# Chunked, paced loading of the layer-norm rows, with a rescheduled first-layer mixer: deferred high-half copy, new hop table, earlier score masking

A Trainium2 kernel in raw Bass, reviewed for correctness before it was run.

## The reference

~~~python
import math
import jax
import jax.numpy as jnp
from jax import lax
import numpy as np
D_MODEL = 2048
BATCH = 1
SEQ = 256
DEPTH = 2
SB_WIDTH = D_MODEL // 2
SB_HEAD_DIM = 128
SB_HEADS = SB_WIDTH // SB_HEAD_DIM
QBLOCK = 128
RW_WIDTH = D_MODEL - SB_WIDTH
RW_HEAD_DIM = 64
RW_HEADS = RW_WIDTH // RW_HEAD_DIM
RW_DECAY_LORA = 64
RW_A_LORA = 64
RW_V_LORA = 32
RW_GATE_LORA = 160
RW_LNX_EPS = 64e-5
RW_KK_EPS = 1e-12
GDN_K_HEADS = 16
GDN_V_HEADS = 32
GDN_HEAD_DIM = 128
GDN_KEY_WIDTH = GDN_K_HEADS * GDN_HEAD_DIM
GDN_VAL_WIDTH = GDN_V_HEADS * GDN_HEAD_DIM
GDN_CONV_CH = 2 * GDN_KEY_WIDTH + GDN_VAL_WIDTH
GDN_CONV = 4
GDN_CHUNK = 64
GDN_NORM_EPS = 1e-6
GDN_QK_EPS = 1e-6
D_FF = 4 * D_MODEL
DN_ALPHA = (2 * DEPTH) ** 0.25
DN_BETA = (8 * DEPTH) ** -0.25
LN_EPS = 1e-5
N_EVEN = (DEPTH + 1) // 2
N_ODD = DEPTH // 2
EV_A_COLS = 3 * SB_WIDTH
EV_B_COLS = 3 * RW_WIDTH + RW_DECAY_LORA + RW_A_LORA + RW_GATE_LORA
EV_IN = EV_A_COLS + EV_B_COLS
OD_IN = GDN_CONV_CH + GDN_VAL_WIDTH + 2 * GDN_V_HEADS
kernel_name = 'hybrid_sb_rwkv7_gdn_deepnorm_trunk'
def split_cols(x, sizes):
    return jnp.split(x, [int(i) for i in np.cumsum(sizes)[:-1]], axis=-1)
def to_heads(t, head_dim):
    return t.reshape(t.shape[:-1] + (t.shape[-1] // head_dim, head_dim))
def layer_norm(x, g, b):
    xf = x.astype(jnp.float32)
    mu = jnp.mean(xf, axis=-1, keepdims=True)
    var = jnp.mean(jnp.square(xf - mu), axis=-1, keepdims=True)
    return ((xf - mu) * lax.rsqrt(var + LN_EPS) * g + b).astype(x.dtype)
def l2_normalize(x, eps):
    return x * lax.rsqrt(jnp.sum(x * x, axis=-1, keepdims=True) + eps)
def token_shift(p):
    return jnp.pad(p, ((0, 0), (1, 0), (0, 0)))[:, :-1]
def causal_dwconv(x, w):
    return lax.conv_general_dilated(
        x, w[:, None, :].astype(x.dtype), window_strides=(1,),
        padding=[(w.shape[0] - 1, 0)], dimension_numbers=('NWC', 'WIO', 'NWC'),
        feature_group_count=x.shape[-1])
def stick_breaking_attention(q, k, v):
    bsz, t_len, h, d = q.shape
    nb = t_len // QBLOCK
    qb = q.astype(jnp.float32).reshape(bsz, nb, QBLOCK, h, d).transpose(1, 0, 3, 2, 4)
    kf = k.astype(jnp.float32).transpose(0, 2, 1, 3)
    vf = v.astype(jnp.float32).transpose(0, 2, 1, 3)
    key_pos = jnp.arange(t_len)
    def one_block(args):
        q_blk, start = args
        z = jnp.einsum('bhqd,bhsd->bhqs', q_blk, kf) * (d ** -0.5)
        mask = key_pos[None, :] < (start + jnp.arange(QBLOCK))[:, None]
        log_keep = jnp.where(mask, jax.nn.log_sigmoid(-z), 0.0)
        log_a = z + lax.cumsum(log_keep, axis=3, reverse=True)
        a = jnp.exp(jnp.where(mask, log_a, -jnp.inf))
        return jnp.einsum('bhqs,bhsd->bhqd', a, vf)
    o = lax.map(one_block, (qb, jnp.arange(nb) * QBLOCK))
    return o.transpose(1, 0, 3, 2, 4).reshape(bsz, t_len, h * d)
def rwkv7_scan(r, decay, k, v, kk, a):
    bsz, _, h, n = r.shape
    def step(S, inp):
        r_t, w_t, k_t, v_t, kk_t, a_t = inp
        s_kk = jnp.einsum('bhij,bhj->bhi', S, kk_t)
        S = (S * w_t[:, :, None, :] - s_kk[..., None] * (kk_t * a_t)[:, :, None, :]
             + v_t[..., None] * k_t[:, :, None, :])
        return S, jnp.einsum('bhij,bhj->bhi', S, r_t)
    xs = tuple(jnp.moveaxis(t, 1, 0) for t in (r, decay, k, v, kk, a))
    _, y = lax.scan(step, jnp.zeros((bsz, h, n, n), jnp.float32), xs)
    return jnp.moveaxis(y, 0, 1)
def rwkv7_group(pb, mu, w0, w_up, a0, a_up, g_up, k_k, k_a, r_k, lnx_g, lnx_b,
                v_first, v0, v_up):
    pf = pb.astype(jnp.float32)
    xs = pf + (token_shift(pf) - pf) * mu
    sizes = [RW_WIDTH] * 3 + [RW_DECAY_LORA, RW_A_LORA, RW_GATE_LORA]
    if v_first is not None:
        sizes = sizes + [RW_V_LORA]
    parts = split_cols(xs, sizes)
    r, k, v, w_lo, a_lo, g_lo = parts[:6]
    if v_first is None:
        v_first = v
    else:
        v = v + (v_first - v) * jax.nn.sigmoid(v0 + parts[6] @ v_up)
    w_log = -jax.nn.softplus(-(w0 + jnp.tanh(w_lo) @ w_up)) - 0.5
    decay = jnp.exp(-jnp.exp(w_log))
    a = jax.nn.sigmoid(a0 + a_lo @ a_up)
    g = jax.nn.sigmoid(g_lo) @ g_up
    kk = l2_normalize(to_heads(k * k_k, RW_HEAD_DIM), RW_KK_EPS)
    k = k * (1.0 + (a - 1.0) * k_a)
    rh, kh, vh = (to_heads(t, RW_HEAD_DIM) for t in (r, k, v))
    y = rwkv7_scan(rh, to_heads(decay, RW_HEAD_DIM), kh, vh, kk, to_heads(a, RW_HEAD_DIM))
    mu_y = jnp.mean(y, axis=-1, keepdims=True)
    var_y = jnp.mean(jnp.square(y - mu_y), axis=-1, keepdims=True)
    y = ((y - mu_y) * lax.rsqrt(var_y + RW_LNX_EPS)).reshape(pb.shape[:2] + (RW_WIDTH,))
    y = y * lnx_g + lnx_b
    bonus = jnp.sum(rh * kh * r_k, axis=-1, keepdims=True) * vh
    return (y + bonus.reshape(y.shape)) * g, v_first
def gated_delta_rule_chunked(q, k, v, g, beta):
    bsz, t_len, h, dk = q.shape
    dv = v.shape[-1]
    n_chunks = t_len // GDN_CHUNK
    def to_chunks(t):
        t = t.reshape((bsz, n_chunks, GDN_CHUNK, h) + t.shape[3:])
        return jnp.moveaxis(t, 3, 1)
    q, k, v, g, beta = (to_chunks(t) for t in (q, k, v, g, beta))
    gc = jnp.cumsum(g, axis=-1)
    pos = jnp.arange(GDN_CHUNK)
    lower = pos[:, None] >= pos[None, :]
    strict = pos[:, None] > pos[None, :]
    decay = jnp.exp(jnp.where(lower, gc[..., :, None] - gc[..., None, :], -jnp.inf))
    k_beta = k * beta[..., None]
    kkt = jnp.einsum('bhncd,bhnsd->bhncs', k_beta, k) * decay
    tri = jnp.where(strict, kkt, 0.0) + jnp.eye(GDN_CHUNK, dtype=kkt.dtype)
    rhs = jnp.concatenate([v * beta[..., None], k_beta * jnp.exp(gc)[..., None]], axis=-1)
    sol = lax.linalg.triangular_solve(tri, rhs, left_side=True, lower=True, unit_diagonal=True)
    u, w = sol[..., :dv], sol[..., dv:]
    attn = jnp.where(lower, jnp.einsum('bhncd,bhnsd->bhncs', q, k) * decay, 0.0)
    def step(S, inp):
        q_c, k_c, u_c, w_c, gc_c, attn_c = inp
        v_new = u_c - jnp.einsum('bhcd,bhde->bhce', w_c, S)
        o_c = (jnp.einsum('bhcd,bhde->bhce', q_c * jnp.exp(gc_c)[..., None], S)
               + jnp.einsum('bhcs,bhse->bhce', attn_c, v_new))
        g_last = gc_c[..., -1:]
        S = S * jnp.exp(g_last)[..., None] + jnp.einsum(
            'bhcd,bhce->bhde', k_c * jnp.exp(g_last - gc_c)[..., None], v_new)
        return S, o_c
    xs = tuple(jnp.moveaxis(t, 2, 0) for t in (q, k, u, w, gc, attn))
    _, o = lax.scan(step, jnp.zeros((bsz, h, dk, dv), jnp.float32), xs)
    return o.transpose(1, 0, 3, 2, 4).reshape(bsz, t_len, h, dv)
def gated_deltanet(p, conv_w, a_log, dt_bias, norm_w):
    bsz, t_len, _ = p.shape
    qkv, z, b, a = split_cols(p, [GDN_CONV_CH, GDN_VAL_WIDTH, GDN_V_HEADS, GDN_V_HEADS])
    qkv = jax.nn.silu(causal_dwconv(qkv, conv_w)).astype(jnp.float32)
    q, k, v = split_cols(qkv, [GDN_KEY_WIDTH, GDN_KEY_WIDTH, GDN_VAL_WIDTH])
    rep = GDN_V_HEADS // GDN_K_HEADS
    q = jnp.repeat(l2_normalize(to_heads(q, GDN_HEAD_DIM), GDN_QK_EPS), rep, axis=2) * (GDN_HEAD_DIM ** -0.5)
    k = jnp.repeat(l2_normalize(to_heads(k, GDN_HEAD_DIM), GDN_QK_EPS), rep, axis=2)
    v = to_heads(v, GDN_HEAD_DIM)
    beta = jax.nn.sigmoid(b.astype(jnp.float32))
    g = -jnp.exp(a_log.astype(jnp.float32)) * jax.nn.softplus(a.astype(jnp.float32) + dt_bias)
    o = gated_delta_rule_chunked(q, k, v, g, beta)
    o = o * lax.rsqrt(jnp.mean(o * o, axis=-1, keepdims=True) + GDN_NORM_EPS) * norm_w
    o = o * jax.nn.silu(to_heads(z.astype(jnp.float32), GDN_HEAD_DIM))
    return o.reshape(bsz, t_len, GDN_VAL_WIDTH)
def sq_relu_mlp(x, w1, w2):
    return jnp.square(jax.nn.relu(x @ w1)) @ w2
def setup_inputs(seed: int = 0) -> dict:
    key = jax.random.key(seed)
    keys = iter(jax.random.split(key, 40))
    f32 = jnp.float32
    def normal(shape, scale):
        return jax.random.normal(next(keys), shape, f32) * scale
    def uniform(shape, lo, hi):
        return jax.random.uniform(next(keys), shape, f32, lo, hi)
    E, O, L = N_EVEN, N_ODD, DEPTH
    EV = max(N_EVEN - 1, 0)
    dt = jnp.exp(uniform((O, GDN_V_HEADS), math.log(1e-3), math.log(1e-1)))
    return {
        'x': normal((BATCH, SEQ, D_MODEL), 1.0),
        'ev_w_in': normal((E, D_MODEL, EV_IN), D_MODEL ** -0.5),
        'ev_shift': uniform((E, EV_B_COLS), 0.0, 1.0),
        'ev_w0': uniform((E, RW_WIDTH), -6.5, -1.5),
        'ev_w_up': normal((E, RW_DECAY_LORA, RW_WIDTH), RW_DECAY_LORA ** -0.5),
        'ev_a0': normal((E, RW_WIDTH), 0.1),
        'ev_a_up': normal((E, RW_A_LORA, RW_WIDTH), RW_A_LORA ** -0.5),
        'ev_g_up': normal((E, RW_GATE_LORA, RW_WIDTH), RW_GATE_LORA ** -0.5),
        'ev_k_k': 0.85 + normal((E, RW_WIDTH), 0.02),
        'ev_k_a': 1.0 + normal((E, RW_WIDTH), 0.02),
        'ev_r_k': normal((E, RW_HEADS, RW_HEAD_DIM), 0.1),
        'ev_lnx_g': 1.0 + normal((E, RW_WIDTH), 0.02),
        'ev_lnx_b': normal((E, RW_WIDTH), 0.02),
        'vres_w_down': normal((EV, D_MODEL, RW_V_LORA), D_MODEL ** -0.5),
        'vres_shift': uniform((EV, RW_V_LORA), 0.0, 1.0),
        'vres_v0': 1.0 + normal((EV, RW_WIDTH), 0.1),
        'vres_v_up': normal((EV, RW_V_LORA, RW_WIDTH), RW_V_LORA ** -0.5),
        'ev_w_out': normal((E, SB_WIDTH + RW_WIDTH, D_MODEL), (SB_WIDTH + RW_WIDTH) ** -0.5 * DN_BETA),
        'od_w_in': normal((O, D_MODEL, OD_IN), D_MODEL ** -0.5),
        'od_conv': normal((O, GDN_CONV, GDN_CONV_CH), GDN_CONV ** -0.5),
        'od_a_log': jnp.log(uniform((O, GDN_V_HEADS), 1.0, 16.0)),
        'od_dt_bias': dt + jnp.log(-jnp.expm1(-dt)),
        'od_norm_w': 1.0 + normal((O, GDN_HEAD_DIM), 0.02),
        'od_w_out': normal((O, GDN_VAL_WIDTH, D_MODEL), GDN_VAL_WIDTH ** -0.5 * DN_BETA),
        'ln1_g': 1.0 + normal((L, D_MODEL), 0.02),
        'ln1_b': normal((L, D_MODEL), 0.02),
        'mlp_w1': normal((L, D_MODEL, D_FF), D_MODEL ** -0.5),
        'mlp_w2': normal((L, D_FF, D_MODEL), D_FF ** -0.5 * DN_BETA),
        'ln2_g': 1.0 + normal((L, D_MODEL), 0.02),
        'ln2_b': normal((L, D_MODEL), 0.02),
    }
def reference(x, ev_w_in, ev_shift, ev_w0, ev_w_up, ev_a0, ev_a_up, ev_g_up, ev_k_k,
              ev_k_a, ev_r_k, ev_lnx_g, ev_lnx_b, vres_w_down, vres_shift, vres_v0,
              vres_v_up, ev_w_out, od_w_in, od_conv, od_a_log, od_dt_bias, od_norm_w,
              od_w_out, ln1_g, ln1_b, mlp_w1, mlp_w2, ln2_g, ln2_b):
    v_first = None
    for layer in range(DEPTH):
        if layer % 2 == 0:
            e = layer // 2
            if e == 0:
                w_in, mu, v0, v_up = ev_w_in[0], ev_shift[0], None, None
            else:
                w_in = jnp.concatenate([ev_w_in[e], vres_w_down[e - 1]], axis=1)
                mu = jnp.concatenate([ev_shift[e], vres_shift[e - 1]])
                v0, v_up = vres_v0[e - 1], vres_v_up[e - 1]
            p = x @ w_in
            sb_q, sb_k, sb_v = split_cols(p[..., :EV_A_COLS], [SB_WIDTH] * 3)
            o_sb = stick_breaking_attention(to_heads(sb_q, SB_HEAD_DIM),
                                            to_heads(sb_k, SB_HEAD_DIM),
                                            to_heads(sb_v, SB_HEAD_DIM))
            o_rw, v_first = rwkv7_group(p[..., EV_A_COLS:], mu, ev_w0[e], ev_w_up[e], ev_a0[e],
                                        ev_a_up[e], ev_g_up[e], ev_k_k[e], ev_k_a[e], ev_r_k[e],
                                        ev_lnx_g[e], ev_lnx_b[e], v_first, v0, v_up)
            h = jnp.concatenate([o_sb, o_rw], axis=-1).astype(x.dtype) @ ev_w_out[e]
        else:
            o = layer // 2
            h = gated_deltanet(x @ od_w_in[o], od_conv[o], od_a_log[o], od_dt_bias[o],
                               od_norm_w[o]).astype(x.dtype) @ od_w_out[o]
        x = layer_norm(DN_ALPHA * x + h.astype(x.dtype), ln1_g[layer], ln1_b[layer])
        x = layer_norm(DN_ALPHA * x + sq_relu_mlp(x, mlp_w1[layer], mlp_w2[layer]).astype(x.dtype),
                       ln2_g[layer], ln2_b[layer])
    return x
_drawn_inputs = setup_inputs
def setup_inputs(seed=0):
    import zlib
    import numpy as np
    out = dict(_drawn_inputs(seed))
    spreads = {}
    factors = {'ev_w_up': 8.0,
     'ev_a0': 8.0,
     'ev_k_k': 8.0,
     'ev_k_a': 8.0,
     'ev_lnx_g': 8.0,
     'ev_lnx_b': 8.0,
     'od_norm_w': 8.0}
    for name, (base, spread) in spreads.items():
        noise = np.random.default_rng([zlib.crc32(name.encode()), seed]).standard_normal(out[name].shape)
        drawn = base * np.exp(spread * noise) if base else spread * noise
        out[name] = jnp.asarray(drawn.astype(out[name].dtype))
    for name, factor in factors.items():
        out[name] = (out[name] * factor).astype(out[name].dtype)
    return out
~~~

## The kernel before

This version passed the check below.

Parts that the change does not touch are left out, as marked.

~~~python
from contextlib import ExitStack
import concourse.bass as bass
from concourse import mybir
F32 = mybir.dt.float32
F32R = mybir.dt.float32r
ALU = mybir.AluOpType
ACT = mybir.ActivationFunctionType
P = 128
D = 2048
T = 256
KT = D // P
TT = T // P
UK = 2
UNITS = KT // UK
RING = 4
LAND = 4
WIDE = 512
NARROW = 384
GROUPS = 8
FF = 4 * D
FG = FF // D
ALPHA = 4.0 ** 0.25
LN_EPS = 1e-5
LNX_EPS = 64e-5
KK_EPS = 1e-12
SB_SCALE = 128.0 ** -0.5
LEAD = 2
P_GROUPS0 = 1
P_OUT0 = P_GROUPS0 + 2 * GROUPS
P_MLP0 = P_OUT0 + 4
P_L1 = P_MLP0 + 8 * FG
P_OUT1A = P_L1 + 3 * 5
P_L1B = P_OUT1A + 4
P_OUT1B = P_L1B + 3 * 3
P_MLP1 = P_OUT1B + 4
PANELS = P_MLP1 + 8 * FG
B_OUT0 = P_OUT0
B_MLP0 = B_OUT0 + 8
B_L1 = B_MLP0 + 8 * FG
B_OUT1A = B_L1 + 3 * 5
B_L1B = B_OUT1A + 4
B_OUT1B = B_L1B + 3 * 3
B_MLP1 = B_OUT1B + 8
HOPS0 = (3, 3, 1, 2, 2, 1) + 20 * (1,)
HOPS0Z = HOPS0[:-1] + (4,)
HOPS_LORA = 16 * (1,)
HOPS1S = (3, 3, 3, 3, 3, 2, 3) + 14 * (1,) + (3, 2, 3, 3, 3)
HOPS1W = HOPS1S[:21] + (3, 2, 2, 2, 3, 2)
HOPS_SOLO = 12 * (4,)
HOPS_GATES = 8 * (2,) + (5,) + 9 * (3,)
HOPS_X = 8 * (1,)
X_PIECES = ((0, 1), (1, 2), (2, 4), (4, 6), (6, 8))
HOPS_MLP = 64 * (1,)
HOPS_E = 2 * (1,) + 31 * (2,)
HOPS_G = 2 * (1,) + HOPS_GATES[1:]
HC = 64
QUADS = ((0, 0), (1, 1), (0, 1), (1, 0))
C_ID, C_ONES, C_LV, C_M0, C_I64, C_M0T = 0, 128, 256, 416, 480, 544
C_SHARED = 608
C0_BIG, C0_TRI, C0_BO, C0_BO64, C0_RW, C0_RST = 0, 384, 512, 640, 768, 896
C0_N = 1152
C1_GM, C1_SL = 0, 256
C1_N = 384
WS = 53215 - 36864 - C_SHARED - 32 - 6 * KT + (UNITS - LAND) * UK * WIDE - 2048 - 192
# ... lines 65 to 81 left out
def hop_of(half, halves, hops):
    share = 0
    for y, h in enumerate(hops):
        share += h
        if share * halves > half * sum(hops):
            return y
def interleave(mixer, hops, units, one, ends, hook, ahead, begun=False, late=None, u0=0,
               wait=None):
    if not begun:
        for u in range(LEAD):
            one(u0 + u)
    wait = wait or (1 if mixer else 2)
    hops = hops if mixer else units * (1,)
    for y in range(len(hops) + wait + 1):
        if mixer and y < len(hops):
            next(mixer)
        for u in range(units):
            if hop_of(2 * u, 2 * units, hops) == y and (ahead or u + LEAD < units):
                one(u0 + u + LEAD)
        for j, e in enumerate(ends):
# ... lines 102 to 118 left out
def trunk(nc, stop, x, xt, w384, w512, wba, consts, c0, c1, prm0, lora, conv, rows1, normw, ln, lnt, out):
    ctx = ExitStack()
    with ctx:
        def sb(name, shape, dt=F32):
            return ctx.enter_context(nc.sbuf_tensor(name, shape, dt))
        sems = {}
        def S(name):
            if name not in sems:
                sems[name] = ctx.enter_context(nc.semaphore(name))
# ... lines 128 to 142 left out
        ppf, mpf = (ctx.enter_context(nc.psum_tensor(name, [P, 4 * WIDE], F32)) for name in ("pp", "mp"))
# ... lines 144 to 190 left out
        KR = lay(2 * T).rearrange("p (f w t c) -> p f w t c", f=2, w=2, t=TT)
        bt, kt_, gg, rk = lay(T), lay(T), lay(T), lay(T)
        btr = lay(T)
        BK, UV = (r2(lay(4 * P), a=4) for _ in range(2))
        tokw = r2(lay(2 * P), a=2)
        GMf = lay(2048)
        GM = GMf[:, 0:1024].rearrange("p (n h r c) -> p n h r c", n=4, h=2, r=2)
# ... lines 198 to 213 left out
        UT = gmask[:, 0:P]
# ... lines 215 to 219 left out
        AT = Ef[:, 0:1024].rearrange("p (c h t) -> p c h t", c=TT, h=4)
# ... lines 221 to 225 left out
        KQ = KQf.rearrange("p (c j w t) -> p c j w t", c=TT, j=2, w=2)
# ... lines 227 to 241 left out
        on = r2(Ef[:, 1536:2048], a=4)
        wba_sb, wbh, wbl = r2(Ef[:, 0:1024], a=KT), hTh[:, :, 0:64], hTl[:, :, 0:64]
        bas = Ef[:, 1024:1024 + T]
        gates = lay(7 * 64).rearrange("p (s c h) -> p s c h", s=7, c=TT)
# ... lines 246 to 264 left out
        def _(sp):
            sp.dma_start(xstage[:, 0:WIDE], xt[:, 0:WIDE]).then_inc(S("x_in0"), 16)
            def load(n, src, width):
                for q in range(UNITS):
                    sp.wait_ge(S("lo_ready"), n * UNITS + (q + 1 + UNITS - LAND))
                    sp.dma_start(raw[:, q % LAND, :, 0:width], src[:, q, :, :]).then_inc(S(f"landed{q % LAND}"), 16)
            with sp.Fori(0, P_OUT0) as i:
                load(i, w384[bass.ds(i * UNITS, UNITS)].rearrange("q p k c -> p q k c"), NARROW)
            with sp.Fori(0, 4 if stop == 1 else PANELS - P_OUT0) as i:
                load(i + P_OUT0, w512[bass.ds(i * UNITS, UNITS)].rearrange("q p k c -> p q k c"), WIDE)
            o = out.rearrange("(t p) d -> p t d", p=P)
            for r in range(8):
                t, c = divmod(r, 4) if stop != 1 else divmod(r, TT)[::-1]
                sp.wait_ge(S("x_ready"), (0 if stop == 1 else 54) + r + 1)
                sp.dma_start(o[:, t, c * WIDE:(c + 1) * WIDE], xres[:, t, c * WIDE:(c + 1) * WIDE]).then_inc(S("stored"), 16)
            sp.wait_ge(S("stored"), 16 * 8)
        @block.gpsimd
        def _(pool):
            def load_ln(k):
                pool.wait_ge(S("ws_free"), k + 1)
                pool.dma_start(lng, ln[2 * k:2 * k + 1, :].partition_broadcast(P)).then_inc(S("ln_in"), 16)
                pool.dma_start(lnb, ln[2 * k + 1:2 * k + 2, :].partition_broadcast(P)).then_inc(S("ln_in"), 16)
            pool.wait_ge(S("x_in1"), 16)
            for n in (3, 4):
                lo, hi = X_PIECES[n]
                pool.dma_start(xstage[:, lo * WIDE:hi * WIDE], xt[:, lo * WIDE:hi * WIDE]).then_inc(S(f"x_in{n}"), 16)
            pool.wait_ge(S("x_in4"), 16)
            pool.dma_start(prmf, prm0).then_inc(S("prm_in"), 16)
            pool.dma_start(cc[:, :], consts).then_inc(S("masks_in"), 16)
            pool.dma_start(k0, c0).then_inc(S("masks_in"), 16)
            pool.dma_start(lnT[:, :, :, :], lnt.rearrange("p (k s c) -> p k s c", k=3, s=2)).then_inc(S("masks_in"), 16)
            pool.wait_ge(S("xlo"), 8)
            pool.dma_start(xres[:, :, :], x.rearrange("(t p) d -> p t d", p=P)).then_inc(S("residual_in"), 16)
            with pool.Fori(0, GROUPS) as i:
                pool.wait_ge(S("lora_used"), i + 1)
                pool.dma_start(lw, lora[bass.ds(i, 1)].rearrange("a p (w c) -> p (a w) c", w=3)).then_inc(S("lora_in"), 16)
            load_ln(0)
            if stop == 1:
                return
            load_ln(1)
            pool.dma_start(wba_sb, wba).then_inc(S("wba_in"), 16)
            pool.wait_ge(S("x_transposed"), 2)
            pool.dma_start(k1, c1).then_inc(S("c1_in"), 16)
            pool.dma_start(cw, conv).then_inc(S("c1_in"), 16)
            pool.dma_start(r1, rows1.partition_broadcast(P)).then_inc(S("c1_in"), 16)
            pool.dma_start(nw, normw).then_inc(S("c1_in"), 16)
            load_ln(2)
            load_ln(3)
        @block.tensor
        def _(pe):
# ... lines 315 to 317 left out
            def unit(n, u, mode, act, buf, width, ks, first=None, end=False, half=None, ready=None, ends=False):
                ah, al = act
                if first is not None and half != 1:
                    pe.wait_ge(S("evacuated"), first)
                if half != 1:
                    pe.wait_ge(S("lo_ready"), n * UNITS + (u + 1 + UNITS))
                if ready is not None and half != 1:
                    pe.wait_ge(S("hid_ready"), ready)
                slot = u % RING
                halves = (0, 1) if half is None else (half,)
                for j in range(TT if mode == "A" else width // P):
                    for kk in halves:
                        k = ks[kk]
                        c = slice(j * P, (j + 1) * P)
                        if mode == "E":
                            o = quad[buf][:, j * WIDE:(j + 1) * WIDE]
                            mm(o, wh[:, slot, kk, c], aT[:, k, :, :].rearrange("p a b -> p (a b)"),
                               start=first is not None and kk == 0, stop=False, skip_group_check=True)
                            last = mm(o[:, 0:T], wl[:, slot, kk, c], ah[:, k, :], start=False, stop=end and kk == 1,
                                      skip_group_check=True)
                            continue
                        if mode == "B":
                            o = pp[buf][:, j * T:(j + 1) * T]
                            pairs = [(wh[:, slot, kk, c], ah[:, k, :]), (wh[:, slot, kk, c], al[:, k, :]),
                                     (wl[:, slot, kk, c], ah[:, k, :])]
                            opens = first is not None and kk == 0 and j % 2 == 0
                        else:
                            o = ring[buf][:, j * WIDE:(j + 1) * WIDE]
# ... lines 346 to 382 left out
            def drive(one, units, u0=0, mixer=None, hops=()):
# ... lines 384 to 392 left out
                assert next(mixer, "over") == "over"
            def late(one, u_late, name, seen):
                def held(u, half=None):
                    if u == u_late and half == 0:
# ... lines 397 to 399 left out
            A, H = (aTh, aTl), (hTh, hTl)
            def first_x():
                for y in range(UNITS):
                    pe.wait_ge(S("xlo"), y + 1)
                    yield
            def new_x(k):
# ... lines 406 to 428 left out
                for y in range(UNITS + 1):
                    if 0 < y <= 6:
                        turn(y + 1)
                    pe.wait_ge(S("xlo"), 9 * k + y)
                    yield
            pe.sem_inc(S("unit_used"), RING)
# ... lines 435 to 444 left out
            def first_gates():
                for y in range(16):
# ... lines 447 to 449 left out
                    yield
            def mix0(m, ahead=True):
                m1 = m + 1
                yield
                pe.wait_ge(S("evacuated"), 2 * m + (2 + P_GROUPS0 + 2))
                nc.tensor.transpose(mb[2][:, 0:P], sbq[:, 2, 0:P], ident)
                nc.tensor.transpose(mb[2][:, P:T], sbq[:, 2, P:T], ident)
                mm(mb[3][:, 0:T], sbq[:, 1, 0:P], sbq[:, 0, :], start=True, stop=True, skip_group_check=True)
                mm(mb[3][:, T:T + P], sbq[:, 1, P:T], sbq[:, 0, P:T], start=True, stop=True,
                   skip_group_check=True).then_inc(S("scores"), 1)
                pe.wait_ge(S("rw_o"), m1)
                pe.wait_ge(S("ksq"), m1)
                mm(mb[1][:, 0:T], bo, ksq, start=True, stop=True, skip_group_check=True).then_inc(S("kss"), 1)
# ... lines 463 to 594 left out
                yield
            def group0(i):
                return blocks(i * 2 + P_GROUPS0, i * 2 + P_GROUPS0, "B", A, (0, 1), NARROW)
            pe.wait_ge(S("masks_in"), 48)
# ... lines 599 to 608 left out
            def mlp(n0, b0, k):
                def body(f, mixer=None, late=0, over=False):
                    n, b = f * 8 + n0, f * 8 + b0
                    drive(blocks(n, b, "E", A, (0, 1, 0, 1), WIDE), 4 * UNITS, 0, mixer, HOPS_E)
# ... lines 613 to 786 left out
        def _(act):
# ... lines 788 to 806 left out
            def new_x(k):
# ... lines 808 to 811 left out
                def high(r):
# ... lines 813 to 817 left out
                    if r >= 2:
                        act.wait_ge(S("xlo"), 9 * k + r - 1)
                    st(part(r, 0))
                    if r:
# ... lines 822 to 873 left out
            def gates(m):
                act.wait_ge(S("gates_psum"), m + 1)
                st(go(ew[:, 0:T], mb[0][:, 0:T], ACT.Exp, scale=-1.0, bias=nprm[:, bass.ds(m, 1), 0]))
                go(ew[:, T:2 * T], mb[1][:, 0:T], ACT.Exp, scale=-1.0,
                   bias=nprm[:, bass.ds(m, 1), 1]).then_inc(S("gates_exp"), 1)
                yield
                act.wait_ge(S("gates_bounded"), m + 1)
# ... lines 881 to 890 left out
            def mix0(m, ahead=True):
# ... lines 892 to 913 left out
                act.wait_ge(S("sb_o"), m1)
                nc.scalar.copy(hTh[:, bass.ds(m * 2, 1), :], mb[3][:, 0:T].unsqueeze(1)).then_inc(S("sb_hi"), 1)
                yield
                yield
# ... lines 918 to 932 left out
                for lv in range(1, 5):
                    if lv == 1:
                        st(nc.scalar.copy(BK[half(0), :, :], r2(mb[1][half(0), :], a=4)))
                    elif lv == 4:
                        next(next_gates, None)
                    yield
                    if lv == 1:
                        st(nc.scalar.copy(BK[half(1), 1:4, :], r2(mb[1][half(1), 0:3 * P], a=3)))
                        nc.scalar.copy(BK[half(1), 0, :], mb[1][half(1), 3 * P:4 * P]).then_inc(S("tok_ready"), 1)
                    elif lv == 2:
                        next(next_gates, None)
                    yield
# ... lines 945 to 957 left out
                    else:
                        next(next_gates, None)
                    if c == 3:
                        act.wait_ge(S("y_psum"), 4 * m1)
                        for i in range(2):
                            last = nc.scalar.copy(r2(yT[half(i), :], a=4),
                                                  mb[2][half(i), :].rearrange("p (n h c) -> p n h c", n=4, h=2)[:, :, i, :])
                            if i == 0:
                                st(last)
                        last.then_inc(S("yT"), 1)
                    yield
                act.wait_ge(S("yc"), m1)
                go(ksq, yc, ACT.Square).then_inc(S("ysq"), 1)
                yield
                act.wait_ge(S("yvar"), m1)
                st(go(ksq, mb[0][:, T:2 * T], ACT.Ln, bias=eps_lnx))
                st.settle()
                go(ksq, ksq, ACT.Exp, scale=-0.5).then_inc(S("yrstd"), 1)
                act.wait_ge(S("rw_o"), m1 + 1)
                nc.scalar.copy(hTh[:, bass.ds(m * 2 + 1, 1), :], yn.unsqueeze(1)).then_inc(S("rw_hi"), 1)
                yield
            def group0(i, first=False, last=False):
                n = i * 2 + P_GROUPS0
                def one(u):
                    if last and u >= 2 * UNITS:
                        split(P_OUT0, u - 2 * UNITS, WIDE)
                    else:
                        split(n + u // UNITS, u % UNITS, NARROW)
                def hook(j, after):
                    if after:
                        return
                    used(n, j * UNITS + UNITS - 1)
                    if j == 0:
                        if not first:
                            act.wait_ge(S("shifted"), i * 2 - 1)
                        nc.scalar.copy(pb[:, :, 1:T + 1], r2(pp[0][:, 0:3 * T], a=3)).then_inc(S("evacuated"), 1)
                    else:
                        if not first:
                            act.wait_ge(S("scores"), i)
                        st(go(sbq[:, 0, :], pp[1][:, 0:T], ACT.Copy, scale=SB_SCALE))
                        nc.scalar.copy(sbq[:, 1:3, :], r2(pp[1][:, T:3 * T], a=2)).then_inc(S("evacuated"), 1)
                return 2 * UNITS, one, (7, 15), hook, True, True
            def wide(n):
                return lambda u: split(n + u // UNITS, u % UNITS, WIDE)
            def nothing(j, after):
                pass
            interleave(lora_acts(), HOPS_LORA, *group0(0, True))
            st.leave_straight()
            PER = 19
            with act.Fori(1, GROUPS - 1) as i:
                st.enter(i - 1, PER)
                interleave(mix0(i - 1), HOPS0, *group0(i))
            st.leave(GROUPS - 2)
            interleave(mix0(GROUPS - 2), HOPS0, *group0(GROUPS - 1, last=True))
            interleave(mix0(GROUPS - 1, False), HOPS0Z, 24, wide(P_OUT0), (), nothing, True, begun=True)
            st.leave_straight()
            interleave(None, (), 8, wide(P_OUT0), (), nothing, stop != 1, begun=True, u0=24)
            layer_norm(0)
            if stop == 1:
                return
            def mlp(n0, b0, k):
                def body(f, ahead, mixer=None):
                    n = f * 8 + n0
                    def hook(j, after):
                        if j >= 4:
                            return
                        seen = f * 4 + (4 * FG * k + j + 1)
                        if not after:
                            used(n, j * UNITS + UNITS - 1)
                            act.wait_ge(S("hid_ready"), seen)
                            nc.scalar.copy(r2(hid, a=4), r2(quad[j % 2][:, :], a=4)[:, :, T:2 * T]).then_inc(S("hid_act"), 1)
                        else:
                            act.wait_ge(S("hid_sq"), seen)
                            nc.scalar.copy(hTh[:, 4 * j:4 * j + 4, :], r2(hid, a=4)).then_inc(S("hid_act"), 1)
                    interleave(mixer, HOPS_MLP, 8 * UNITS, wide(n), [UNITS * j + UNITS - 1 for j in range(8)], hook, ahead,
                               begun=True, wait=2)
                body(0, True, then(new_x(2 * k + 1), 56))
                with act.Fori(1, FG - 1) as f:
# ... lines 1036 to 1040 left out
            def conv_first(g, js):
                act.wait_ge(S("evacuated"), (B_L1 if g < 5 else B_L1B - 15) + 3 * g + 3 + js[0] // 4)
                for j in js:
                    last = go(qkv[:, j, :], cbuf[:, j, 3:T + 3], ACT.Copy, scale=cw[:, bass.ds(g, 1), 4 * j + 3])
                    if j != js[-1]:
                        st(last)
# ... lines 1047 to 1079 left out
            def mix1(g, gl, free=None, whole=False, more=True):
# ... lines 1081 to 1132 left out
                st(go(skc, lnss[:, :, 2:4], ACT.Exp, scale=0.5))
                go(wkc, lnss[:, :, 2:4], ACT.Exp, scale=-1.0).then_inc(S("cols"), 1)
                yield
                sigmoid(E1[:, 4:8, :], "v")
# ... lines 1137 to 1144 left out
                act.wait_ge(S("vT"), g1)
                act.wait_ge(S("cols"), g1)
                for c in range(TT):
                    for j in range(2):
# ... lines 1149 to 1214 left out
                yield
            def group1(n, par, before=None, late=False):
                def hook(j, after):
                    if after or j == 2:
# ... lines 1219 to 1253 left out
        def _(dve):
# ... lines 1255 to 1264 left out
            def first_x():
                def low(y):
                    dve.wait_ge(S("xhi"), y + 1)
                    ks = slice(UK * y, UK * y + UK)
                    tt(aTl[:, ks, :], r2(xstage[:, y * WIDE:(y + 1) * WIDE], a=UK), f(aTh[:, ks, :]),
                       ALU.subtract).then_inc(S("xlo"), 1)
                for q in range(LEAD):
                    low(q)
# ... lines 1273 to 1278 left out
            def new_x(k):
# ... lines 1280 to 1287 left out
                def low(r):
                    dve.wait_ge(S("xhi"), 9 * k + r + 1)
                    ks = slice(UK * r, UK * r + UK)
                    tt(aTl[:, ks, :], scaled_x[r % 2], f(aTh[:, ks, :]), ALU.subtract).then_inc(S("xlo"), 1)
                def low_one(e):
                    dve.wait_ge(S("xhi"), 9 * k + e)
                    tt(aTl[:, e, :], scaled_x[0][:, e, :], f(aTh[:, e, :]), ALU.subtract).then_inc(S("xlo"), 1)
                dve.wait_ge(S("ln_rstd"), TT * (k - 1) + 1)
                norm(0, 0, 1)
# ... lines 1297 to 1303 left out
                norm(1, 2, 4)
                low_one(1)
                low(1)
                yield
                for r in range(2, UNITS):
                    if r < 4:
                        norm(0, 2 * r, 2 * r + 2)
                        norm(1, 2 * r, 2 * r + 2)
                    low(r)
                    yield
                yield
            def residual(k, per):
                for r in range(8):
                    c, t = divmod(r, TT)
                    cols = slice(c * WIDE, (c + 1) * WIDE)
                    o = xres[:, t, cols]
                    if r == 0:
                        dve.wait_ge(S("x_transposed"), k)
                    st(tt(o, o, lng[:, cols], ALU.mult))
                    st.settle()
                    tt(o, o, lnb[:, cols], ALU.add).then_inc(S("x_ready"), 1)
                    if r % per == per - 1:
                        yield
                if k in (1, 3):
                    dve.wait_ge(S("x_ready"), 18 * k)
                    dve.sem_inc(S("ws_free"), 1)
            def used(n, u):
                dve.wait_ge(S("unit_used"), n * UNITS + (u + 1 + RING))
            def add_residual(b, j, buf, scale, stat):
                dve.wait_ge(S("evacuated"), b + 2)
                o = xres[:, :, j * WIDE:(j + 1) * WIDE]
                if scale:
                    stt(o, o, ALPHA, r2(ring[buf], a=TT), ALU.mult, ALU.add).then_inc(S("evacuated"), 1)
                else:
                    tt(o, o, r2(ring[buf], a=TT), ALU.add).then_inc(S("evacuated"), 1)
                if stat:
                    dve.wait_ge(S("evacuated"), b + 3)
                    for t in range(TT):
                        st(nc.vector.bn_stats(stats[:, t, j, :], xres[:, t, j * WIDE:(j + 1) * WIDE]))
            def sigmoid_tail(ap):
                st(ts(ap, ap, 1e30, 1.0, ALU.min, ALU.add))
                st.settle()
                st(nc.vector.reciprocal(ap, ap))
                st.settle()
            def layer_norm(k):
                dve.wait_ge(S("ln_in"), 32 * (k + 1))
                dve.wait_ge(S("ln_var"), TT * (k + 1))
            def last_panel(n, b, u, buf, k, after=lambda t: None):
                dve.wait_ge(S("evacuated"), b + 2)
                cols = slice(3 * WIDE, 4 * WIDE)
                for t in range(TT):
                    o, add = xres[:, t, cols], ring[buf][:, t * WIDE:(t + 1) * WIDE]
                    if t == 0:
                        dve.wait_ge(S("tail"), k + 1)
                        st(tt(o, o, add, ALU.add))
                        st.settle()
                    else:
                        used(n, u)
                        tt(o, o, add, ALU.add).then_inc(S("evacuated"), 1)
                        dve.wait_ge(S("evacuated"), b + 3)
                    st(nc.vector.bn_stats(stats[:, t, 3, :], o))
                    st.settle()
                    nc.vector.bn_aggr(mv[:, t, :], stats[:, t, :, :].rearrange("p c s -> p (c s)")).then_inc(S("ln_var"), 1)
                    after(t)
            def final(t):
                dve.wait_ge(S("ln_in"), 32 * 4)
                dve.wait_ge(S("ln_var"), TT * 3 + t + 1)
                for c in range(4):
                    ln_tile(3, TT * c + t)
            def ln_tile(k, r):
                c, t = divmod(r, TT)
                cols = slice(c * WIDE, (c + 1) * WIDE)
                o = xres[:, t, cols]
                st(stt(o, o, mv[:, t, 0:1], lng[:, cols], ALU.subtract, ALU.mult))
                st.settle()
                if c == 0:
                    dve.wait_ge(S("ln_rstd"), TT * k + t + 1)
                stt(o, o, rstd[:, t:t + 1], lnb[:, cols], ALU.mult, ALU.add).then_inc(S("x_ready"), 1)
            dve.sem_inc(S("lo_ready"), UNITS)
            for ap, v in ((eps_ln, LN_EPS), (eps_lnx, LNX_EPS), (eps_kk, KK_EPS), (eps_l2, 1e-6), (ln_decay, -0.5)):
                st(nc.vector.memset(ap, v))
            nc.vector.memset(ln_qs, -3.5 * 0.6931471805599453).then_inc(S("eps_ready"), 1)
            st(nc.vector.memset(pb[:, :, 0:1], 0.0))
            nc.vector.memset(lobuf[:, :, 0:1], 0.0).then_inc(S("zeroed"), 1)
# ... lines 1388 to 1420 left out
            def shift(m):
                par = lambda j: prm[:, bass.ds(m, 1), j]
                dve.wait_ge(S("evacuated"), m * 2 + (P_GROUPS0 + 3))
                for j in range(3):
                    st(tt(rkv[:, j, :], pb[:, j, 0:T], pb[:, j, 1:T + 1], ALU.subtract))
# ... lines 1426 to 1438 left out
                dve.wait_ge(S("gates_exp"), m + 1)
                ts(ew, ew, 1e18, None, ALU.min).then_inc(S("gates_bounded"), 1)
                yield
                dve.wait_ge(S("gates0"), m + 1)
                st(nc.vector.tensor_tensor_scan(cum, rst, sigw, 0.0, ALU.mult, ALU.add))
                st.settle()
                tt(pexc, cum, sigw, ALU.subtract).then_inc(S("cum"), 1)
                yield
            dve.wait_ge(S("masks_in"), 48)
            def mix0(m, ahead=True):
                m1 = m + 1
                par = lambda j: prm[:, bass.ds(m, 1), j]
                pieces = shift(m1) if ahead else iter(())
                next_gates = gates(m1) if ahead else iter(())
                dve.wait_ge(S("gates0"), m1)
                st(ts(k2, av, 1.0, par(6), ALU.subtract, ALU.mult))
                st.settle()
                st(stt(k2, k2, 1.0, rkv[:, 1, :], ALU.add, ALU.mult))
                yield
                dve.wait_ge(S("scores"), m1)
                tt(sbc, mb[3][:, 0:384], sbbig, ALU.add).then_inc(S("sb_masked"), 1)
                chunks = lambda a: a.rearrange("p (t f c) -> p t f c", t=TT, f=2)
                keys = lambda w: KR[:, :, w, :, :].rearrange("p f t c -> p t f c")
                dve.wait_ge(S("powers"), m1)
                st(tt(keys(1), chunks(rkv[:, 0, :]), chunks(pinc), ALU.mult))
                st.settle()
                st(tt(kt_, k2, pinv, ALU.mult))
                dve.wait_ge(S("rkk"), m1)
                st(tt(kkt, kk0, ksq, ALU.mult))
                dve.wait_ge(S("softplus"), m1)
                stt(sbb, sbc, 0.0, sbb, ALU.max, ALU.add).then_inc(S("lkeep"), 1)
                st.settle()
                st(tt(bt, kkt, av, ALU.mult))
                st(tt(keys(0), chunks(kkt), chunks(pexc), ALU.mult))
                yield
                dve.wait_ge(S("lcum"), m1)
                tt(sba, sbc, mb[2][:, 0:384], ALU.subtract).then_inc(S("loga"), 1)
                st.settle()
                st(tt(btr[:, 0:3 * HC], bt[:, HC:T], pinv[:, HC:T], ALU.mult))
                st(nc.vector.tensor_copy(pends, pinc.rearrange("p (n c) -> p n c", c=HC)[:, :, HC - 1]))
                tt(btr[:, 3 * HC:T], bt[:, 0:HC], pinv[:, 0:HC], ALU.mult).then_inc(S("operands"), 1)
                yield
                dve.wait_ge(S("sb_hi"), m1)
                tt(hTl[:, bass.ds(m * 2, 1), :], mb[3][:, 0:T].unsqueeze(1), f(hTh[:, bass.ds(m * 2, 1), :]),
                   ALU.subtract).then_inc(S("sb_lo"), 1)
                yield
# ... lines 1485 to 1491 left out
                for e in range(2):
                    st(tt(Qr[half(e), :, :].rearrange("p (h t) c -> p h t c", h=2),
                          GM[half(e), :, :, 0, :].rearrange("p (t f) h c -> p f h t c", f=2)[:, 1 - e],
                          pairT[half(e), :].unsqueeze(1).unsqueeze(1).to_broadcast([HC, 2, TT, HC]), ALU.mult))
                st.settle()
                tt(Qr, Qr, rep(eye64, 4), ALU.add).then_inc(S("Q0_ready"), 1)
# ... lines 1498 to 1504 left out
                for lv in range(1, 6):
# ... lines 1506 to 1513 left out
                    if lv == 5:
                        for t in range(TT):
                            r = slice(HC * t, HC * t + 32)
                            last = tt(XT0[r, :, :, :].rearrange("p h e c -> p (h e c)"),
                                      XT0[r, :, :, :].rearrange("p h e c -> p (h e c)"), mb[2 + t][r, 0:T], ALU.add)
# ... lines 1519 to 1545 left out
                for c in range(4):
                    t, hf = divmod(c, 2)
                    R = half(1 - hf)
# ... lines 1549 to 1569 left out
                dve.wait_ge(S("yrstd"), m1)
                st(tt(yn, yc, ksq, ALU.mult))
                st.settle()
                st(ts(yn, yn, par(8), par(9), ALU.mult, ALU.add))
                st(tt(yc, mb[1][:, 0:T], vkeep, ALU.mult))
                st.settle()
                st(tt(yn, yn, yc, ALU.add))
                st.settle()
                tt(yn, yn, gg, ALU.mult).then_inc(S("rw_o"), 1)
                dve.wait_ge(S("rw_hi"), m1)
                tt(hTl[:, bass.ds(m * 2 + 1, 1), :], yn.unsqueeze(1), f(hTh[:, bass.ds(m * 2 + 1, 1), :]),
                   ALU.subtract).then_inc(S("mix0_out"), 1)
                dve.wait_ge(S("mix0_out"), m1)
                yield
            def nothing(j, after):
                pass
            def narrow(n, last=False):
                def one(u):
                    if last and u >= 2 * UNITS:
                        split(P_OUT0, u - 2 * UNITS, WIDE)
                    else:
                        split(n + u // UNITS, u % UNITS, NARROW)
                return one
            def wide(n):
                return lambda u: split(n + u // UNITS, u % UNITS, WIDE)
            def out_hook(n, b, bufs, per, u0, scale, stat, norm=None):
                def hook(j, after):
                    if not after:
                        if j == 3 and norm is not None:
                            last_panel(n, b + 3, u0 + 4 * per - 1, bufs[3], norm)
                            return
                        used(n, u0 + per * j + per - 1)
                        add_residual(b + j, j, bufs[j], scale, stat)
                return [per * j + per - 1 for j in range(4)], hook
            interleave(lora_acts(), HOPS_LORA, 2 * UNITS, narrow(P_GROUPS0), (), nothing, True, True)
            st.leave_straight()
            PER = 40
            with dve.Fori(1, GROUPS - 1) as i:
                st.enter(i - 1, PER)
                interleave(mix0(i - 1), HOPS0, 2 * UNITS, narrow(i * 2 + P_GROUPS0), (), nothing, True, True)
            st.leave(GROUPS - 2)
            interleave(mix0(GROUPS - 2), HOPS0, 2 * UNITS, narrow(2 * GROUPS - 1, True), (), nothing, True, True)
            dve.wait_ge(S("residual_in"), 16)
            interleave(mix0(GROUPS - 1, False), HOPS0Z, 24, wide(P_OUT0), *out_hook(P_OUT0, B_OUT0, (0, 1, 0, 1), 6, 0, True, False), True,
                       begun=True)
            dve.sem_inc(S("ws_free"), 1)
            st.leave_straight()
            interleave(None, (), 8, wide(P_OUT0), *out_hook(P_OUT0, B_OUT0 + 4, (0, 1, 0, 1), 2, 24, False, True, 0), stop != 1,
                       begun=True, u0=24, wait=1)
            layer_norm(0)
            if stop == 1:
                for r in range(8):
                    ln_tile(0, r)
                return
            def mlp(n0, b0, k):
                def body(f_, ahead, last, mixer=None):
                    n = f_ * 8 + n0
                    def hook(j, after):
                        seen = f_ * 4 + (4 * FG * k + j + 1)
                        if j < 4 and not after:
                            dve.wait_ge(S("hid_act"), seen * 2 - 1)
                            tt(r2(hid, a=4), r2(hid, a=4), r2(quad[j % 2][:, :], a=4)[:, :, 0:T],
                               ALU.add).then_inc(S("evacuated"), 1)
                            dve.wait_ge(S("evacuated"), f_ * 8 + (b0 + j + 3))
                            stt(hid, hid, 0.0, hid, ALU.max, ALU.mult).then_inc(S("hid_sq"), 1)
                        elif j < 4:
                            dve.wait_ge(S("hid_act"), seen * 2)
                            tt(hTl[:, 4 * j:4 * j + 4, :], r2(hid, a=4), f(hTh[:, 4 * j:4 * j + 4, :]),
                               ALU.subtract).then_inc(S("hid_ready"), 1)
                        elif j >= 4 and not after:
                            if last and j == 7:
                                last_panel(n, f_ * 8 + (b0 + 7), 8 * UNITS - 1, 3, 1)
                                return
                            used(n, j * UNITS + UNITS - 1)
                            add_residual(f_ * 8 + (b0 + j), j - 4, j - 4, mixer is not None, last)
                    interleave(mixer, HOPS_MLP, 8 * UNITS, wide(n), [UNITS * j + UNITS - 1 for j in range(8 if ahead else 7)], hook, ahead,
                               begun=True, wait=2)
                body(0, True, False, then(new_x(2 * k + 1), 6, residual(2 * k + 1, 1), 42))
                with dve.Fori(1, FG - 1) as f_:
# ... lines 1649 to 1654 left out
            def tap(g, js, k, end=False):
                for j in js:
                    last = stt(qkv[:, j, :], cbuf[:, j, k:T + k], cw[:, bass.ds(g, 1), 4 * j + k], qkv[:, j, :],
                               ALU.mult, ALU.add)
                    if j != js[-1] or not end:
                        st(last)
                if end:
# ... lines 1662 to 1713 left out
            def mix1(g, b, gl, whole=False, more=True):
# ... lines 1715 to 1770 left out
                tt(qkv[:, 4:8, :], qkv[:, 4:8, :], E1[:, 4:8, :], ALU.mult).then_inc(S("v_act"), 1)
                dve.wait_ge(S("cols"), g1)
                w4 = wc.rearrange("p c (j r) -> p c j r", r=2)
                st(tt(w4, heads(beta), two(wkc), ALU.mult))
# ... lines 1775 to 2010 left out
STOP = 0
def kernel(**inputs):
# ... lines 2013 to 2019 left out
    for name, a in laid.items():
        a = _np.ascontiguousarray(a)
        arrays[f"in_{name}_dram"] = a
        args[name] = nc.dram_tensor(f"in_{name}_dram", a.shape, _mybir.dt.from_np(a.dtype), kind="ExternalInput").ap()
    args["out"] = nc.dram_tensor("out_0_dram", (T, D), _mybir.dt.float32, kind="ExternalOutput").ap()
# ... lines 2025 to 2028 left out
~~~

## The change

The two 1 MB broadcast loads of each layer norm's gain and bias are cut into four column chunks. They are paced so that they compete less with the weight stream: for norms 0 and 2 by the progress of `new_x`, for norms 1 and 3 by the landing of the previous chunk. `layer_norm` no longer waits for the rows; `residual` waits for each chunk just before using it. In the even-layer mixer, ScalarE's copy of the RWKV output moves to the `late` slot of `interleave`. VectorE masks the scores one hop earlier under the new hop table `HOPS0S`, so neither engine holds up weight splitting.

~~~diff
--- before.py
+++ after.py
@@ -42,8 +42,9 @@
 B_OUT1B = B_L1B + 3 * 3
 B_MLP1 = B_OUT1B + 8
 HOPS0 = (3, 3, 1, 2, 2, 1) + 20 * (1,)
 HOPS0Z = HOPS0[:-1] + (4,)
+HOPS0S = (2, 2, 3, 2, 2, 1) + 20 * (1,)
 HOPS_LORA = 16 * (1,)
 HOPS1S = (3, 3, 3, 3, 3, 2, 3) + 14 * (1,) + (3, 2, 3, 3, 3)
 HOPS1W = HOPS1S[:21] + (3, 2, 2, 2, 3, 2)
 HOPS_SOLO = 12 * (4,)
@@ -281,10 +282,16 @@
         @block.gpsimd
         def _(pool):
             def load_ln(k):
                 pool.wait_ge(S("ws_free"), k + 1)
-                pool.dma_start(lng, ln[2 * k:2 * k + 1, :].partition_broadcast(P)).then_inc(S("ln_in"), 16)
-                pool.dma_start(lnb, ln[2 * k + 1:2 * k + 2, :].partition_broadcast(P)).then_inc(S("ln_in"), 16)
+                for c in range(4):
+                    cols = slice(c * WIDE, (c + 1) * WIDE)
+                    if k in (0, 2):
+                        pool.wait_ge(S("xlo"), 9 * (k + 1) + 2 * c + 1)
+                    elif c:
+                        pool.wait_ge(S("ln_in"), 128 * k + 32 * c)
+                    pool.dma_start(lng[:, cols], ln[2 * k:2 * k + 1, cols].partition_broadcast(P)).then_inc(S("ln_in"), 16)
+                    pool.dma_start(lnb[:, cols], ln[2 * k + 1:2 * k + 2, cols].partition_broadcast(P)).then_inc(S("ln_in"), 16)
             pool.wait_ge(S("x_in1"), 16)
             for n in (3, 4):
                 lo, hi = X_PIECES[n]
                 pool.dma_start(xstage[:, lo * WIDE:hi * WIDE], xt[:, lo * WIDE:hi * WIDE]).then_inc(S(f"x_in{n}"), 16)
@@ -972,11 +979,14 @@
                 act.wait_ge(S("yvar"), m1)
                 st(go(ksq, mb[0][:, T:2 * T], ACT.Ln, bias=eps_lnx))
                 st.settle()
                 go(ksq, ksq, ACT.Exp, scale=-0.5).then_inc(S("yrstd"), 1)
-                act.wait_ge(S("rw_o"), m1 + 1)
-                nc.scalar.copy(hTh[:, bass.ds(m * 2 + 1, 1), :], yn.unsqueeze(1)).then_inc(S("rw_hi"), 1)
-                yield
+                yield
+            def rw_high(m):
+                def copy():
+                    act.wait_ge(S("rw_o"), m + 2)
+                    nc.scalar.copy(hTh[:, bass.ds(m * 2 + 1, 1), :], yn.unsqueeze(1)).then_inc(S("rw_hi"), 1)
+                return copy
             def group0(i, first=False, last=False):
                 n = i * 2 + P_GROUPS0
                 def one(u):
                     if last and u >= 2 * UNITS:
@@ -1005,12 +1015,13 @@
             st.leave_straight()
             PER = 19
             with act.Fori(1, GROUPS - 1) as i:
                 st.enter(i - 1, PER)
-                interleave(mix0(i - 1), HOPS0, *group0(i))
+                interleave(mix0(i - 1), HOPS0S, *group0(i), late=rw_high(i - 1))
             st.leave(GROUPS - 2)
-            interleave(mix0(GROUPS - 2), HOPS0, *group0(GROUPS - 1, last=True))
-            interleave(mix0(GROUPS - 1, False), HOPS0Z, 24, wide(P_OUT0), (), nothing, True, begun=True)
+            interleave(mix0(GROUPS - 2), HOPS0S, *group0(GROUPS - 1, last=True), late=rw_high(GROUPS - 2))
+            interleave(mix0(GROUPS - 1, False), HOPS0Z, 24, wide(P_OUT0), (), nothing, True, begun=True,
+                       late=rw_high(GROUPS - 1))
             st.leave_straight()
             interleave(None, (), 8, wide(P_OUT0), (), nothing, stop != 1, begun=True, u0=24)
             layer_norm(0)
             if stop == 1:
@@ -1318,8 +1329,10 @@
                     cols = slice(c * WIDE, (c + 1) * WIDE)
                     o = xres[:, t, cols]
                     if r == 0:
                         dve.wait_ge(S("x_transposed"), k)
+                    if t == 0:
+                        dve.wait_ge(S("ln_in"), 128 * (k - 1) + 32 * (c + 1))
                     st(tt(o, o, lng[:, cols], ALU.mult))
                     st.settle()
                     tt(o, o, lnb[:, cols], ALU.add).then_inc(S("x_ready"), 1)
                     if r % per == per - 1:
@@ -1345,9 +1358,8 @@
                 st.settle()
                 st(nc.vector.reciprocal(ap, ap))
                 st.settle()
             def layer_norm(k):
-                dve.wait_ge(S("ln_in"), 32 * (k + 1))
                 dve.wait_ge(S("ln_var"), TT * (k + 1))
             def last_panel(n, b, u, buf, k, after=lambda t: None):
                 dve.wait_ge(S("evacuated"), b + 2)
                 cols = slice(3 * WIDE, 4 * WIDE)
@@ -1365,9 +1377,9 @@
                     st.settle()
                     nc.vector.bn_aggr(mv[:, t, :], stats[:, t, :, :].rearrange("p c s -> p (c s)")).then_inc(S("ln_var"), 1)
                     after(t)
             def final(t):
-                dve.wait_ge(S("ln_in"), 32 * 4)
+                dve.wait_ge(S("ln_in"), 128 * 4)
                 dve.wait_ge(S("ln_var"), TT * 3 + t + 1)
                 for c in range(4):
                     ln_tile(3, TT * c + t)
             def ln_tile(k, r):
@@ -1453,11 +1465,14 @@
                 dve.wait_ge(S("gates0"), m1)
                 st(ts(k2, av, 1.0, par(6), ALU.subtract, ALU.mult))
                 st.settle()
                 st(stt(k2, k2, 1.0, rkv[:, 1, :], ALU.add, ALU.mult))
-                yield
+                if not ahead:
+                    yield
                 dve.wait_ge(S("scores"), m1)
                 tt(sbc, mb[3][:, 0:384], sbbig, ALU.add).then_inc(S("sb_masked"), 1)
+                if ahead:
+                    yield
                 chunks = lambda a: a.rearrange("p (t f c) -> p t f c", t=TT, f=2)
                 keys = lambda w: KR[:, :, w, :, :].rearrange("p f t c -> p t f c")
                 dve.wait_ge(S("powers"), m1)
                 st(tt(keys(1), chunks(rkv[:, 0, :]), chunks(pinc), ALU.mult))
@@ -1605,11 +1620,11 @@
             st.leave_straight()
             PER = 40
             with dve.Fori(1, GROUPS - 1) as i:
                 st.enter(i - 1, PER)
-                interleave(mix0(i - 1), HOPS0, 2 * UNITS, narrow(i * 2 + P_GROUPS0), (), nothing, True, True)
+                interleave(mix0(i - 1), HOPS0S, 2 * UNITS, narrow(i * 2 + P_GROUPS0), (), nothing, True, True)
             st.leave(GROUPS - 2)
-            interleave(mix0(GROUPS - 2), HOPS0, 2 * UNITS, narrow(2 * GROUPS - 1, True), (), nothing, True, True)
+            interleave(mix0(GROUPS - 2), HOPS0S, 2 * UNITS, narrow(2 * GROUPS - 1, True), (), nothing, True, True)
             dve.wait_ge(S("residual_in"), 16)
             interleave(mix0(GROUPS - 1, False), HOPS0Z, 24, wide(P_OUT0), *out_hook(P_OUT0, B_OUT0, (0, 1, 0, 1), 6, 0, True, False), True,
                        begun=True)
             dve.sem_inc(S("ws_free"), 1)
~~~

## The check

The check is the build for the chip, then a run in the instruction-level simulator with its race detector on. The run must end, and the outputs must be finite and agree with the reference within bounds. The ways it can end:

A. it passes
B. a data race: two accesses to the same memory (SBUF, PSUM or DRAM) that nothing orders, a PSUM bank conflict among them
C. a semaphore race: a wait that different increments can meet, or an increment or clear that is not ordered with a wait and can change what the wait sees
D. deadlock or hang: instructions wait on each other for ever, whether the build finds the cycle, the simulator stops, or the run times out
E. NaN or inf turns up in an output or on the way
F. wrong values: finite, but they differ from the reference by more than the check allows
G. a read of memory that was never written or still holds another tile's data, or an access out of bounds
H. the build refuses the kernel: no space, an operand or instruction that the hardware rules do not allow, or a check of the builder such as low-precision accumulation
I. the chip stops the program with an error

## The review, before the run

**`ln_in`, the riskiest place.** Each chunk issues two DMAs of +16, so a norm adds 8 × 16 = 128. The totals agree: `128 * (k - 1) + 32 * (c + 1)` in `residual` and `128 * 4` in `final`. What matters is whether a partial wait names particular DMAs.

- **Norms 1 and 3.** `elif c: pool.wait_ge(S("ln_in"), 128 * k + 32 * c)` makes chunk c start only after chunk c-1 has landed. The value 160 can then only mean chunk 0 of norm 1. This is safe.
- **Norms 0 and 2.** The only gate is `pool.wait_ge(S("xlo"), 9 * (k + 1) + 2 * c + 1)`, giving 10, 12, 14, 16 for norm 0 and 28, 30, 32, 34 for norm 2. VectorE makes these increments in `new_x`, and they say nothing about the landing of an earlier chunk.
- **The consumer.** `then(new_x(2 * k + 1), 6, residual(2 * k + 1, 1), 42)` runs `residual` after all nine `xlo` increments. When VectorE reaches `ln_in >= 32`, the pool may have issued all eight DMAs. The value 32 can be made from parts of chunks 0 to 3, or from any two DMAs.
- **No queue order to rely on.** The Trainium skill's DMA page says that DMAs on one queue do not complete in order. It also says that two DMAs in flight on one semaphore can satisfy a wait before the first has landed.
- **Timing.** Pacing and six idle hops probably let everything land first, but that is not an ordering edge. A detector that works from ordering should object at `residual(1)`, r = 0. It would then lack proof that `lng[:, 0:512]` and `lnb[:, 0:512]` are written.

The old code issued two DMAs and waited for both, so it had no such wait. The rest of the file uses a semaphore per in-flight slot (`landed{q % LAND}`, `x_in{n}`) or waits for the full total (`masks_in` 48).

**Reachability of the `xlo` gates.** `first_x` gives 8, and each `new_x` adds 2 + 1 + 6 = 9. Norm 0 sees 9 to 17 and norm 2 sees 27 to 35, so every value is reached before `residual` waits. There is no cycle. `stop == 1` would hang, but `STOP = 0`.

**Reuse of `lng` and `lnb`.** After residual(1) and residual(3), `ws_free` is raised after `x_ready >= 18 * k`, so their reads are finished before the next load. Safe there.

**`late=rw_high`.** ScalarE still waits for `rw_o >= m + 2`, the old value. VectorE still blocks on `rw_hi` before `hTl`. The hook that may now come first waits for unit 15 of the PE. `HOPS0S` has VectorE prepare that unit at hop 20, before it blocks in hop 25, so no cycle appears. PE still guards `mb[1]` with `pe.wait_ge(S("rw_o"), m1)`. The copy carries no `st`, so `PER = 19` stands.

**`HOPS0S`.** Both tables have 26 hops and sum to 32. Unit 3 moves to hop 1 and unit 4 to hop 2. If PE keeps `HOPS0`, it needs unit 3 at hop 2 and unit 4 at hop 3. VectorE's hop 0 now waits for `scores`, which PE issues at hop 1 after units 0 and 1a; both units were prepared in the previous call. This holds if `drive` advances the mixer before the matmuls, as `interleave` does.

**Earlier `sbc` write.** It no longer follows the split of unit 2, and so loses an implied order after ScalarE's hop 0. It matters only if `sbc` aliases something ScalarE uses there; the layout is not shown.

**Numerics and shapes.** The arithmetic is unchanged. The chunk slices cover all 2048 columns, and `t == 0` puts the wait on the first use of each chunk.

Least trust: the `if k in (0, 2)` branch of `load_ln`, read together with the partial wait in `residual`.

A 0.32, B 0.07, C 0.52, D 0.05, E 0.005, F 0.01, G 0.01, H 0.01, I 0.005

Forecast: C

## The result

The version failed with a semaphore race.

~~~text
SemaphoreRace: DVE (I-21563) waits for semaphore $118 ln_in >= 32, which can be met by Pool (I-249) (incremented it to 16), Pool (I-250) (incremented it to 32) and also by Pool (I-258) (incremented it to 112), Pool (I-259) (incremented it to 128): on hardware the wait may pass after either.
~~~

## The repair

A later version passed the same check. Against the failing version:

~~~diff
--- before.py
+++ after.py
@@ -281,19 +281,19 @@
             sp.wait_ge(S("stored"), 16 * 8)
         @block.gpsimd
         def _(pool):
             def load_ln(k):
                 pool.wait_ge(S("ws_free"), k + 1)
                 for c in range(4):
                     cols = slice(c * WIDE, (c + 1) * WIDE)
                     if k in (0, 2):
                         pool.wait_ge(S("xlo"), 9 * (k + 1) + 2 * c + 1)
-                    elif c:
+                    if c:
                         pool.wait_ge(S("ln_in"), 128 * k + 32 * c)
                     pool.dma_start(lng[:, cols], ln[2 * k:2 * k + 1, cols].partition_broadcast(P)).then_inc(S("ln_in"), 16)
                     pool.dma_start(lnb[:, cols], ln[2 * k + 1:2 * k + 2, cols].partition_broadcast(P)).then_inc(S("ln_in"), 16)
             pool.wait_ge(S("x_in1"), 16)
             for n in (3, 4):
                 lo, hi = X_PIECES[n]
                 pool.dma_start(xstage[:, lo * WIDE:hi * WIDE], xt[:, lo * WIDE:hi * WIDE]).then_inc(S(f"x_in{n}"), 16)
             pool.wait_ge(S("x_in4"), 16)
             pool.dma_start(prmf, prm0).then_inc(S("prm_in"), 16)
~~~

## Why

**The lines.** `load_ln` now issues eight DMAs per norm, each adding 16 to the one semaphore `ln_in`. For norms 0 and 2, only this line separates one chunk from the next:

`pool.wait_ge(S("xlo"), 9 * (k + 1) + 2 * c + 1)`

VectorE raises `xlo` in `new_x`. It tells the pool how far the splitting of x has got and says nothing about whether the previous chunk's DMAs have landed. The branch that does wait for landing is an `elif`, so only norms 1 and 3 reach it.

On the other side, `residual` waits for partial counts:

`dve.wait_ge(S("ln_in"), 128 * (k - 1) + 32 * (c + 1))`

**The arithmetic.** The wait in the message is for 32. That value arises only for k = 1, c = 0: 128 × 0 + 32 × 1. It is meant to say that chunk 0 of `lng` and of `lnb` is in place.

In issue order the eight increments of norm 0 bring `ln_in` to 16, 32, 48, 64, 80, 96, 112 and 128. The tool's 16 and 32 are therefore the two DMAs of chunk 0. Its 112 and 128 are the seventh and eighth, the two DMAs of chunk 3.

For norm 0 the `xlo` gates are 10, 12, 14 and 16. `first_x` and `new_x` together reach 17, and VectorE makes the increments past 8 in `new_x`, which `then(new_x(2 * k + 1), 6, residual(2 * k + 1, 1), 42)` names before `residual`. Once VectorE stands at the wait, nothing stops the pool from having issued chunk 3 while chunk 0 is still in flight. Parts of the increments of chunks 0 to 3 can then supply the 32, and the wait would pass without all of chunk 0 having landed.

The old code issued two DMAs per norm and waited for both, `32 * (k + 1)`. A wait for the total of everything issued so far cannot be met by a part of it. The split made partial totals meaningful without making them unambiguous.

**The repair.** `elif c:` becomes `if c:`. Norms 0 and 2 keep their `xlo` pacing and also wait for `128 * k + 32 * c`. Chunk c is issued only after all DMAs of chunks 0 to c-1 have completed, so for norm 0 the values 32, 64, 96 and 128 can each come only from the chunks they are meant for.

Across norms, `residual(1)` waits for 128 at c = 3 before it reaches `dve.sem_inc(S("ws_free"), 1)`. `load_ln(1)` therefore starts with nothing of norm 0 in flight.

This cures the fault: the DMAs are really ordered. The price is that only one chunk's pair is in flight at a time. The pool waits on its own earlier DMAs, so the new wait cannot form a cycle.

**What has nothing to do with it.** `HOPS0S`, `rw_high` in the `late` slot and the earlier `sbc` masking are all unchanged by the repair, and the repaired version passed with them. The removed wait in `layer_norm`, which was the old full-total wait, is not restored either.

**What is not settled.** The message names chunks 0 and 3 but not 1 and 2; nothing shown says why. The message concerns this wait alone; the waits for 64 and 96 in norm 0 and the matching partial waits in norm 2 are not in it. By the same reasoning they are ambiguous too (not run).

## On a chip

It could do harm: the Trainium skill's DMA page states that two DMAs in flight on one semaphore can satisfy a wait before the first has fully landed, and reports stale partitions seen on trn2 for that reason. Here VectorE could multiply `xres` by parts of `lng`, or add parts of `lnb`, that have not arrived, giving silently wrong values. Whether the `xlo` pacing would in practice leave enough time is shown by nothing here.

## The review in hindsight

The forecast was right, and the message names the place the review trusted least. The deciding step was to ask, for each partial wait, which DMAs could make up its value: "The value 32 can be made from parts of chunks 0 to 3, or from any two DMAs."

It got there by comparing the two branches of `load_ln`. The `ln_in` wait for norms 1 and 3 orders each chunk after the landing of the previous one, while the `xlo` gate for norms 0 and 2 tracks only VectorE's progress. It also kept timing apart from ordering: the pacing and idle hops "probably let everything land first, but that is not an ordering edge."

Its clearing of `ws_free`, the `xlo` counts, `HOPS0S` and `rw_high` agrees with the repaired version, which left all of them as they were and passed. The weight it left on a pass went against its own argument, since it had already found no edge that closed the gap.

## What to carry to other kernels

When one transfer is split into chunks that share a semaphore, and the consumer's single full-total wait becomes a series of partial waits, check for each partial value whether later chunks can be in flight when it is waited for. A gate on a progress counter that does not itself depend on the landings paces the issue but does not order the landings. Look for a wait on the previous chunk's count before the next is issued, as in the repair, or, following the skill's DMA page, for a semaphore per in-flight slot; in either case check what else can add to each count. Check every branch of the issuing code, since here one branch had the wait and its sibling did not.
